# A change to a kernel

A Trainium2 kernel in raw Bass. Each change is traced through the code before it is run; then its result is given, and at the end why.

## The inputs

From the reference program:

~~~python
D_MODEL = 1024
BATCH = 1
SEQ = 512
DEPTH = 1
DEC_BATCH = 8
DEC_SEQ = 16
PAST_LEN = 256
CHUNK = 64
EPS = 1e-6
ROPE_BASE = 10000.0
RET_HEADS = 8
RET_DK = 64
RET_DV = 64
MLA_HEADS = 8
MLA_NOPE = 64
MLA_ROPE = 32
MLA_V = 64
MLA_Q_RANK = 256
MLA_KV_RANK = 256
Q_BLOCK = 128
RET_QK_W = RET_HEADS * RET_DK
RET_V_W = RET_HEADS * RET_DV
MLA_OUT_W = MLA_HEADS * MLA_V
MIX_W = RET_V_W + MLA_OUT_W
IN_COLS = 2 * RET_QK_W + 2 * RET_V_W + MLA_Q_RANK + MLA_KV_RANK + MLA_ROPE
PEER_HEADS = 8
PEER_N_KEYS = 128
PEER_N_EXPERTS = PEER_N_KEYS * PEER_N_KEYS
PEER_DK = 256
PEER_TOPK = 16
PEER_BLOCK = 256
kernel_name = 'hybrid_retention_mla_peer_stream'
_drawn_inputs = setup_inputs
def setup_inputs(seed: int = 0) -> dict:
    key = jax.random.key(seed)
    ks = jax.random.split(key, 20)
    f32 = jnp.float32
    def nrm(k, shape, scale):
        return jax.random.normal(k, shape, f32) * scale
    def gain(k, shape):
        return 1.0 + 0.02 * jax.random.normal(k, shape, f32)
    return {
        'x_prompt': nrm(ks[0], (BATCH, SEQ, D_MODEL), 1.0),
        'x_sample': nrm(ks[1], (DEC_BATCH, DEC_SEQ, D_MODEL), 1.0),
        'cache_mla_ckv': nrm(ks[2], (DEPTH, DEC_BATCH, PAST_LEN, MLA_KV_RANK), 1.0),
        'cache_mla_krope': nrm(ks[3], (DEPTH, DEC_BATCH, PAST_LEN, MLA_ROPE), 1.0),
        'state_retention': nrm(ks[4], (DEPTH, DEC_BATCH, RET_HEADS, RET_DK, RET_DV), 0.5),
        'ln1_w': gain(ks[5], (DEPTH, D_MODEL)),
        'w_in': nrm(ks[6], (DEPTH, D_MODEL, IN_COLS), D_MODEL ** -0.5),
        'ret_gn_w': gain(ks[7], (DEPTH, RET_V_W)),
        'mla_q_norm_w': gain(ks[8], (DEPTH, MLA_Q_RANK)),
        'mla_w_uq': nrm(ks[9], (DEPTH, MLA_Q_RANK, MLA_HEADS, MLA_NOPE + MLA_ROPE), MLA_Q_RANK ** -0.5),
        'mla_kv_norm_w': gain(ks[10], (DEPTH, MLA_KV_RANK)),
        'mla_w_uk': nrm(ks[11], (DEPTH, MLA_KV_RANK, MLA_HEADS, MLA_NOPE), MLA_KV_RANK ** -0.5),
        'mla_w_uv': nrm(ks[12], (DEPTH, MLA_KV_RANK, MLA_HEADS, MLA_V), MLA_KV_RANK ** -0.5),
        'w_o': nrm(ks[13], (DEPTH, MIX_W, D_MODEL), MIX_W ** -0.5),
        'ln2_w': gain(ks[14], (DEPTH, D_MODEL)),
        'peer_w_q': nrm(ks[15], (DEPTH, D_MODEL, PEER_HEADS * PEER_DK), D_MODEL ** -0.5),
        'peer_sub_keys': nrm(ks[16], (DEPTH, PEER_HEADS, 2, PEER_N_KEYS, PEER_DK // 2), (PEER_DK // 2) ** -0.5),
        'peer_u': nrm(ks[17], (DEPTH, PEER_N_EXPERTS, D_MODEL), D_MODEL ** -0.5),
        'peer_v': nrm(ks[18], (DEPTH, PEER_N_EXPERTS, D_MODEL), PEER_HEADS ** -0.5),
        'lnf_w': gain(ks[19], (D_MODEL,)),
    }
def setup_inputs(seed=0):
    import zlib
    import numpy as np
    out = dict(_drawn_inputs(seed))
    spreads = {}
    factors = {'ret_gn_w': 13.089,
     'mla_q_norm_w': 7.588,
     'mla_kv_norm_w': 2.736,
     'lnf_w': 22.76,
     'ln2_w': 13.378}
    for name, (base, spread) in spreads.items():
        noise = np.random.default_rng([zlib.crc32(name.encode()), seed]).standard_normal(out[name].shape)
        drawn = base * np.exp(spread * noise) if base else spread * noise
        out[name] = jnp.asarray(drawn.astype(out[name].dtype))
    for name, factor in factors.items():
        out[name] = (out[name] * factor).astype(out[name].dtype)
    return out
~~~

## The kernel

This version passes the check below. Parts that the changes do not touch are left out, as marked.

~~~python
from contextlib import ExitStack
import numpy as np
import concourse.bass as bass
from concourse import mybir
F32 = mybir.dt.float32
U32 = mybir.dt.uint32
ALU = mybir.AluOpType
ACT = mybir.ActivationFunctionType
AX_X = mybir.AxisListType.X
P = 128
D_MODEL = 1024
SEQ = 512
# ... lines 13 to 17 left out
HEADS = 8
HD = 64
ROPE = 32
RANK = 256
QD = HD + ROPE
IN_COLS = 4 * HEADS * HD + 2 * RANK + ROPE
PROMPT_TILES = SEQ // P
TILES = PROMPT_TILES + 1
SAMPLE = PROMPT_TILES
KD = D_MODEL // P
KEYS = 128
TOPK = 16
EXPERTS = KEYS * KEYS
HP = 2 * HEADS
PICKS = HEADS * TOPK
PARTS = 2
PART_PICKS = PICKS // PARTS
GROUP = 32
SHARE = P // GROUP
ITEMS = P // SHARE
NGROUPS = TILES * PICKS // GROUP
# ... lines 39 to 45 stand in the diff
OFF_CQ, OFF_CKV, OFF_KPE = 2048, 2304, 2560
MASKED = -1e30
LOWEST = -3.0e38
def boundary(t):
# ... lines 50 to 54 left out
    out = []
    for i, check in enumerate(checks):
# ... lines 57 to 65 stand in the diff
            + [("ret_norm", 0, 11), ("silu", 0, 14), ("stats", 0, 2), ("latents", 0, 4)]
            + [("turn_c", 0, 3), ("q_rope", 0, 4), ("q_nope", 0, 6), ("q_lat", 0, 6), ("q_lat", 1, 4)]
            + [("attend", i, attend) for i in range(HEADS + 3)]
            + [("values_up", 0, 11), ("turn_mix", 0, 4)]
            + [("w_o", i, 6) for i in range(4)]
            + [("residual", 0, 5), ("norm2", 0, 4), ("turn_x2", 0, 5)]
            + [("query", i, 7) for i in range(6)] + [("query", 6, 9), ("query", 7, 9), ("query", 8, 15)] + boundary(t))
DOTS = 2
UNITS = PICKS // DOTS
# ... lines 75 to 81 stand in the diff
    if t == 0:
        return [EARLY.count((step, i)) for step, i, _ in steps_of(t)]
    shares = [share for _, _, share in steps_of(t)]
    total = ENDS[t] - ENDS[t - 1]
    upto = [round(total * sum(shares[:i]) / sum(shares)) for i in range(len(shares) + 1)]
    return [after - before for before, after in zip(upto, upto[1:])]
def unit_span(t, step):
    before = (0, *ENDS)[t] + sum(slot_units(t)[:step])
# ... lines 90 to 92 left out
def group_at(number, later):
    g, at = divmod(number - later, GROUP_UNITS)
    return g - 1 if at == 0 and 1 <= g <= NGROUPS else None
# ... lines 96 to 135 left out
def build(nc, a, out):
    g_sample = [float(np.exp(v * DEC_SEQ)) for v in log_decay()]
    ctx = ExitStack()
    with ctx:
        def sb(name, shape, dt=F32):
            return ctx.enter_context(nc.sbuf_tensor(name, shape, dt))
        def sem(name):
            return ctx.enter_context(nc.semaphore(name))
# ... lines 144 to 146 left out
        WB = 3
        wblk = sb("wblk", [P, WB, D_MODEL])
        PJ, MIX, R = 0, 3072, 4096
# ... lines 150 to 166 left out
        ident = sb("ident", [P, P])
        ln1 = sb("ln1", [P, KD])
        ln2 = sb("ln2", [P, D_MODEL])
        lnf = sb("lnf", [P, D_MODEL])
# ... lines 171 to 175 left out
        ckvt = keys_all[:, 1024:2048].rearrange("p (k n) -> p k n", k=2)
        krt = keys_all[0:ROPE, 2048:2560]
# ... lines 178 to 184 stand in the diff
        pair_idx = sb("pair_idx", [P, 2, PICKS], U32)
        dots = sb("dots", [P, 2, GROUP])
        wgt = sb("wgt", [P, SHARE, GROUP])
        ssq1 = sb("ssq1", [P, TILES])
        rstd1 = sb("rstd1", [P, TILES])
        stat = sb("stat", [P, 64])
# ... lines 191 to 200 left out
        xt_pair = three(wv(R, 2 * D_MODEL), KD)
        stage = three(wv(R + 2 * D_MODEL, 2 * 512), 2)
# ... lines 203 to 205 left out
        pj = wv(PJ, IN_COLS)
# ... lines 207 to 250 left out
        bj = three(wv(MIX + 896, 128).bitcast(U32), HEADS)
        sm = [wv(R + 6144 + PART_PICKS * i, PART_PICKS) for i in range(8)]
# ... lines 253 to 259 stand in the diff
            return F[i][0:parts, :].rearrange("p (k n) -> p k n", k=8)
        xt_in, xs_in, consts_in, small_in = (sem("xt0_in"), sem("xt_pair_in")), (sem("xs0_in"), sem("xs_in")), (sem("consts0_in"), sem("consts_in")), sem("small_in")
# ... lines 262 to 273 left out
        xt_ok, mm_in, ev_in = sem("xt_ok"), sem("mm_in"), sem("ev_in")
        xt_pair_ok, ev_pj = sem("xt_pair_ok"), sem("ev_pj")
# ... lines 276 to 287 left out
        tr_p, ev_pt, mm_pv, ev_pv = sem("tr_p"), sem("ev_pt"), sem("mm_pv"), sem("ev_pv")
# ... lines 289 to 291 left out
        ms_2, root_2, x2_ok, tr_x2, ev_x2 = sem("ms_2"), sem("root_2"), sem("x2_ok"), sem("tr_x2"), sem("ev_x2")
        ev_pq, mm_ps, ev_ps = sem("ev_pq"), sem("mm_ps"), sem("ev_ps")
# ... lines 294 to 306 stand in the diff
        def pieces(t):
            return [(P * j, min(P, nkeys(t) - P * j)) for j in range((nkeys(t) + P - 1) // P)]
        block = ctx.enter_context(nc.Block())
        @block.sync
        def _(sp):
# ... lines 312 to 322 left out
            sp.wait_ge(mm_in, NIN)
# ... lines 324 to 338 left out
            for t in range(TILES):
                if t == SAMPLE:
                    sp.wait_ge(state_ok, SAMPLE)
# ... lines 342 to 358 left out
                sp.dma_start(hbuf[:, t % 2, :], a["x_all"][P * t:P * t + P, :]).then_inc(xres_in, 16)
                if t - 1 in PAIRED:
                    for i in range(2):
                        sp.wait_ge(stored[i], 48 * (t // 2 + 1))
                    sp.dma_start(pj, proj_d[t // 2]).then_inc(pj_in, 16)
                if t == SAMPLE - 1:
                    sp.wait_ge(ev_s, 2 * SAMPLE)
                    sp.dma_start(dmask[:, :, :], a["d_sample"]).then_inc(dmask_in, 16)
                if t == SAMPLE:
                    sp.wait_ge(new_ckv_out, 16)
                    for b in range(DEC_BATCH + 2):
                        if b < DEC_BATCH:
                            if b >= 2:
                                sp.wait_ge(mm_sc, SAMPLE * HEADS + b - 1)
# ... lines 373 to 375 left out
                        if b >= 2:
                            c = b - 2
                            if c >= 2:
                                sp.wait_ge(mm_pv, SAMPLE * HEADS + c - 1)
# ... lines 380 to 384 left out
                for i in range(KD + HP):
# ... lines 386 to 388 left out
                    src = a["w_o"][P * i:P * i + P, :] if i < KD else a["w_q"][i - KD]
                    sp.dma_start(wblk[:, n % WB, :], src).then_inc(wblk_in[n % WB], 16)
                    if t == SAMPLE - 1 and i == KD + 4:
                        sp.wait_ge(ev_pv, SAMPLE * HEADS)
                        sp.wait_ge(outs_done, 32 * SAMPLE)
                        for h in range(ST_BUFS):
                            sp.dma_start(st_buf[h], a["state"][h]).then_inc(st_landed[h], 16)
                if t in PAIRED:
                    for b in range(IN_BLOCKS):
                        n = block_base(t) + KD + HP + b
                        sp.wait_ge(wblk_used, n - WB + 1)
                        if b < IN_BLOCKS - 1:
                            dst, src = wblk[:, n % WB, :], a["w_in"][b // 4, :, D_MODEL * (b % 4):D_MODEL * (b % 4 + 1)]
                        else:
                            dst, src = wblk[:, n % WB, 0:KD * ROPE], a["w_in_pe"]
                        sp.dma_start(dst, src).then_inc(wblk_in[n % WB], 16)
                        if b == 1:
                            sp.wait_ge(mm_ps, 4 * (t + 1))
                            sp.dma_start(xt_pair, a["x_t"][:, :, P * (t + 1):P * (t + 3)]).then_inc(xt_in[1], 16)
# ... lines 408 to 412 left out
            sp.wait_ge(outs_done, 16 * (1 + SAMPLE + TILES))
# ... lines 414 to 416 left out
        def _(pool):
            for cb, buf in loads:
                if cb in (3, 4):
                    pool.wait_ge(mm_in, cb - 2)
                src = a["w_in"][cb] if cb < 5 else a["w_in_pe"]
                pool.dma_start(win[buf].rearrange("p k n -> p (k n)"), src).then_inc(win_in[buf], 16)
            nc.gpsimd.memset(spread_w[:, :, :], 0.0).then_inc(spread_zero, 1)
            pool.wait_ge(mm_in, NIN)
            pool.wait_ge(sq_done, TILES)
            def wait_slot(place):
                if place >= SLOTS:
                    table, n = slot_user[place - SLOTS]
                    if table == "u":
                        pool.wait_ge(dot_ok, n + 1)
                    else:
                        pool.wait_ge(rows_done, n + 1)
            def gather_u(n):
# ... lines 434 to 437 left out
                nc.gpsimd.indirect_dma_start(row_slot[u_place(n) % SLOTS], None, a["u"],
                                             bass.IndirectOffsetOnAxis(eidx[:, t % 2, pick:pick + 1], 0)
                                             ).then_inc(row_in[u_place(n) % SLOTS], 16)
            def gather_v(n):
                t, item = divmod(n, PICKS)
                if item % PART_PICKS == 0:
                    pool.wait_ge(idx_ok, SHARE * (n // PART_PICKS + 1))
                wait_slot(v_place(n))
                nc.gpsimd.indirect_dma_start(row_slot[v_place(n) % SLOTS], None, a["v"],
                                             bass.IndirectOffsetOnAxis(pair_idx[:, t % 2, item:item + 1], 0)
                                             ).then_inc(row_in[v_place(n) % SLOTS], 16)
# ... lines 449 to 454 left out
        def _(pe):
            mm, tr = nc.tensor.matmul, nc.tensor.transpose
            def project_first(cb, buf):
                pe.wait_ge(win_in[buf], 16 * (1 + (cb in (3, 4))))
                pe.wait_ge(xt_ok, KD)
                if cb >= 4:
                    pe.wait_ge(ev_in, cb - 3)
                for k in range(KD):
                    last = mm(banks[cb % 4][:, 0:width[cb]], xt[:, k, :], win[buf][:, k, :],
                              start=(k == 0), stop=(k == KD - 1))
                last.then_inc(mm_in, 1)
            for cb, buf in loads:
                project_first(cb, buf)
            pe.wait_ge(consts_in[0], 16 * 5)
            def project(t, b):
                p, cb = t // 2, b // 4
# ... lines 471 to 491 stand in the diff
                    dst = f4(g, HD)
                    for i in range(4):
                        last = tr(dst[:, i, :], qk[:, HD * (4 * g + i):HD * (4 * g + i + 1)], ident[:, :])
# ... lines 495 to 502 left out
            def ret_sums(t):
# ... lines 504 to 511 left out
                if t < SAMPLE:
                    if t >= 1:
                        pe.wait_ge(state_ok, t)
                        for h in range(HEADS):
                            last = mm(f8(3)[:, h, :], q_t[:, h, :], state[:, h, :], start=True, stop=True)
                        last.then_inc(mm_os, 1)
                    for h in range(HEADS):
                        last = mm(f8(0, HD)[:, h, :], kdec[:, HD * h:HD * h + HD], v[:, HD * h:HD * h + HD],
# ... lines 520 to 525 stand in the diff
                mm(F[h % 2][:, :], q_t[:, h, :], st_buf[h % ST_BUFS], start=True, stop=True).then_inc(mm_ss, 1)
                if h >= 1:
                    pe.wait_ge(ev_su, h)
                pe.wait_ge(vm_ok, h + 1)
                mm(F[3][0:HD, :], kdec[:, HD * h:HD * h + HD], vmask[h % 2].rearrange("p b e -> p (b e)"),
                   start=True, stop=True).then_inc(mm_su, 1)
            w4 = w_uq[:, :, :].rearrange("p k (h d) -> p k h d", h=HEADS)
            def turn_c(t):
# ... lines 534 to 538 left out
                for k in range(2):
                    tr(f4(2)[:, k, :], cqn[:, P * k:P * k + P], ident[:, :])
                    tr(f4(2)[:, 2 + k, :], kv_new[:, P * k:P * k + P], ident[:, :])
                tr(F[3][0:ROPE, 0:P], kpe, ident[:, :]).then_inc(tr_c, 1)
            def q_rope(t):
                pe.wait_ge(ev_c, t + 1)
                for k in range(2):
# ... lines 546 to 551 stand in the diff
                        last = mm(f4(1)[half, h // 2, :], w4[:, k, h, 0:HD], cq_t[:, k, :], start=(k == 0), stop=(k == 1))
                last.then_inc(mm_qn, 1)
            def q_lat(t, k):
# ... lines 555 to 593 left out
            def turn_probs(t, u):
# ... lines 595 to 598 left out
                for j, (lo, w) in enumerate(pieces(t)):
                    last = tr(F[2][0:w, P * j:P * j + P], prob[u % 2][:, lo:lo + w], ident[:, :])
                last.then_inc(tr_p, 1)
            def values(t, u):
                n = t * HEADS + u
                pe.wait_ge(ev_pt, n + 1)
                if t == SAMPLE:
                    pe.wait_ge(values_in[u % 2], 32 * (u // 2 + 1))
                if u >= 1:
                    pe.wait_ge(ev_pv, n)
                for k in range(2):
                    for j, (lo, w) in enumerate(pieces(t)):
                        if t < SAMPLE:
                            lhs = ckv[:, j, P * k:P * k + P]
                        else:
                            lhs = ca[u % 2][:, j, P * k:P * k + P] if j < 2 else ca_n[u % 2][:, P * k:P * k + P]
                        last = mm(F[3][:, P * k:P * k + P], lhs, prob_t[u % 2][0:w, P * j:P * j + P],
                                  start=(j == 0), stop=(j == len(pieces(t)) - 1))
                last.then_inc(mm_pv, 1)
            def values_up(t):
                pe.wait_ge(ev_pv, HEADS * (t + 1))
# ... lines 620 to 624 left out
            def turn_mix(t):
                pe.wait_ge(y_ok, t + 1)
                for g in range(2):
                    if g == 1:
                        pe.wait_ge(ev_mo, t + 1)
                    for i in range(4):
                        k = 4 * g + i
                        last = tr(f4(1 + g)[:, i, :], mix[:, P * k:P * k + P], ident[:, :])
                    last.then_inc(tr_mix, 1)
# ... lines 634 to 639 stand in the diff
                    for half, bank in ((0, 3), (1, 0)):
                        last = mm(F[bank][:, :], mix_t[:, k, :], wblk[:, n % WB, 512 * half:512 * half + 512],
                                  start=(k == 0), stop=(k == KD - 1), skip_group_check=True)
# ... lines 643 to 652 stand in the diff
                    pe.wait_ge(ev_x2, 2 * (t + 1))
                g = i // 2
                bank = 3 if g % 2 == 0 else 0
                if g >= 2 and i % 2 == 0:
                    pe.wait_ge(ev_pq, 4 * t + g - 1)
                for hp in (2 * i, 2 * i + 1):
                    n = block_base(t) + KD + hp
                    pe.wait_ge(wblk_in[n % WB], 16 * (n // WB + 1))
                    for k in range(KD):
                        last = mm(f4(bank)[:, hp % 4, :], wblk[:, n % WB, P * k:P * k + P], x2_t[:, k, :],
                                  start=(k == 0), stop=(k == KD - 1))
                    last.then_inc(wblk_used, 1)
            def key_scores(t, g):
# ... lines 666 to 668 left out
                if g >= 2:
                    pe.wait_ge(ev_ps, 4 * t + g - 1)
                for i in range(4):
                    hp = 4 * g + i
                    last = mm(f4(1 + g % 2)[:, i, :], pq_t[:, hp, :], subk[:, hp, :], start=True, stop=True)
# ... lines 674 to 690 stand in the diff
                    pe.wait_ge(y_done, t)
                else:
                    pe.wait_ge(ev_in, NIN)
                for c in range(2):
                    last = mm(acc[:, 512 * c:512 * c + 512], ident[:, :], hbuf[:, t % 2, 512 * c:512 * c + 512],
                              start=True, stop=False, skip_group_check=True)
                last.then_inc(sum_ok, 1)
            def add_row(q):
# ... lines 699 to 701 left out
                if i == 0:
                    pe.wait_ge(spread_ok, g + 1)
                pe.wait_ge(row_in[v_place(q) % SLOTS], 16 * (v_place(q) // SLOTS + 1))
                at = 256 * (i % 4) + ROPE * (i // 4)
                for c in range(2):
                    last = mm(acc[ROPE * (i % 4):ROPE * (i % 4) + ROPE, 512 * c:512 * c + 512],
                              spread_w[:, g % 2, at:at + ROPE], row_slot[v_place(q) % SLOTS][:, 512 * c:512 * c + 512],
# ... lines 709 to 715 stand in the diff
            def run_units(t, step):
                for number in unit_span(t, step):
                    unit(number)
            for t in range(TILES):
                for number, (step, i, _) in enumerate(steps_of(t)):
# ... lines 721 to 749 left out
                    elif step == "turn_x2":
                        turn_x2(t)
                    elif step == "query":
                        if i < HEADS:
                            query(t, i)
                        if i >= 2 and i % 2 == 0:
                            key_scores(t, i // 2 - 1)
                    elif step == "project":
# ... lines 758 to 763 stand in the diff
        @block.scalar
        def _(act):
# ... lines 766 to 777 left out
            for cb in range(NIN):
                act.wait_ge(mm_in, cb + 1)
                nc.scalar.activation(pj[:, 512 * cb:512 * cb + width[cb]], banks[cb % 4][:, 0:width[cb]], ACT.Copy,
                                     scale=rstd1[:, 0:1]).then_inc(ev_in, 1)
            def scale_pair(t):
                act.wait_ge(xt_in[1], 16 * (t // 2 + 1))
                for k in range(KD):
                    nc.scalar.activation(xt_pair[:, k, :], xt_pair[:, k, :], ACT.Copy, scale=ln1[:, k:k + 1]
                                         ).then_inc(xt_pair_ok, 1)
            def project(t, cb):
                p, w = t // 2, width[cb]
# ... lines 789 to 799 stand in the diff
                              ).then_inc(stored[cb % 2], 16)
            def turn_qk(t):
# ... lines 802 to 804 left out
                for g in range(4):
                    act.wait_ge(tr_qk, 4 * t + g + 1)
                    dst = (q_t, q_t, k_t, k_t)[g][:, 4 * (g % 2):4 * (g % 2) + 4, :]
                    copy(dst, f4(g, HD)).then_inc(ev_qk, 1)
                nc.scalar.activation(sgm, pj[:, OFF_G:OFF_G + 512], ACT.Exp, scale=-1.0).then_inc(eg_ok, 1)
# ... lines 810 to 814 left out
            def turn_c(t):
# ... lines 816 to 819 left out
                copy(rt, F[3][0:ROPE, 0:P]).then_inc(ev_c, 1)
            def q_nope(t):
                act.wait_ge(mm_qn, t + 1)
                copy(qn_t, f4(1)).then_inc(ev_qn, 1)
            def q_lat(t, k):
                if k == 0:
                    for g, bank in ((0, 3), (1, 0)):
                        act.wait_ge(tr_pe, 2 * t + g + 1)
                        spread_copy(t, qpe_t, slice(4 * g, 4 * g + 4), f4(bank, ROPE)).then_inc(ev_pe, 1)
                for g in range(2):
                    bank = ((1, 2), (3, 0))[k][g]
                    act.wait_ge(mm_ql, 4 * t + 2 * k + g + 1)
                    spread_copy(t, qlat[:, k, :, :], slice(g, HEADS, 2), f4(bank)).then_inc(ev_ql, 1)
            def exps(t, u):
# ... lines 834 to 838 left out
                nc.scalar.activation(prob[u % 2][:, 0:nk], F[u % 2][:, 0:nk], ACT.Exp, scale=SCALE,
                                     bias=stat[:, 24 + u % 2:25 + u % 2],
                                     accum_out=stat[:, 26 + u % 2:27 + u % 2]).then_inc(exp_ok, 1)
# ... lines 842 to 851 left out
            def copy_values(t, u):
                act.wait_ge(mm_pv, t * HEADS + u + 1)
                src = F[3][:, 0:256].rearrange("p (k n) -> p k n", k=2)
                if t < SAMPLE:
                    copy(olat[:, :, u, :], src).then_inc(ev_pv, 1)
                else:
# ... lines 858 to 860 left out
                    last.then_inc(ev_pv, 1)
            def values_up(t):
                act.wait_ge(mm_mo, t + 1)
                copy(mix[:, 512:1024], F[0][:, :]).then_inc(ev_mo, 1)
            def turn_mix(t):
                for g in range(2):
                    act.wait_ge(tr_mix, 2 * t + g + 1)
                    copy(mix_t[:, 4 * g:4 * g + 4, :], f4(1 + g)).then_inc(ev_mix, 1)
            def turn_x2(t):
                for g in range(2):
                    act.wait_ge(tr_x2, 2 * t + g + 1)
                    copy(x2_t[:, 4 * g:4 * g + 4, :], f4(1 + g)).then_inc(ev_x2, 1)
            def copy_queries(t, g):
# ... lines 874 to 876 left out
                copy(pq_t[:, 4 * g:4 * g + 4, :], f4(3 if g % 2 == 0 else 0)).then_inc(ev_pq, 1)
            def copy_key_scores(t, g):
                act.wait_ge(mm_ps, 4 * t + g + 1)
                copy(sc[:, 4 * g:4 * g + 4, :], f4(1 + g % 2)).then_inc(ev_ps, 1)
            def exp_gates(t, part):
                act.wait_ge(bd_ok, PARTS * t + part + 1)
                nc.scalar.activation(sm[1], sm[0], ACT.Exp).then_inc(be_ok, 1)
            def gelu(g):
                act.wait_ge(dot_ok, GROUP * (g + 1))
                nc.scalar.activation(dots[:, g % 2, :], dots[:, g % 2, :], ACT.Gelu).then_inc(gel_ok, 1)
            def fill(g):
                act.wait_ge(tr_w, g + 1)
                if g < 2:
                    act.wait_ge(spread_zero, 1)
                else:
# ... lines 892 to 898 stand in the diff
            def finish(t):
                act.wait_ge(rows_done, PICKS * (t + 1))
                if t >= 1:
                    act.wait_ge(y_out, 16 * t)
                nc.scalar.activation(ybuf[:, :], acc[:, :], ACT.Square, accum_out=stat[:, 36:37]).then_inc(sq_f, 1)
                act.wait_ge(ms_f, t + 1)
                nc.scalar.activation(stat[:, 38:39], stat[:, 37:38], ACT.Sqrt).then_inc(root_f, 1)
# ... lines 906 to 912 stand in the diff
            def run_units(t, step):
                for number in unit_span(t, step):
                    unit(number)
            for t in range(TILES):
                for number, (step, i, _) in enumerate(steps_of(t)):
                    if step == "turn_qk":
                        turn_qk(t)
                    elif step == "silu":
                        act.wait_ge(ms_gn, t + 1)
                        nc.scalar.activation(stat[:, 8:16], stat[:, 0:8], ACT.Sqrt).then_inc(root_gn, 1)
                    elif step == "latents":
                        act.wait_ge(ms_c, t + 1)
                        nc.scalar.activation(stat[:, 18:20], stat[:, 16:18], ACT.Sqrt).then_inc(root_c, 1)
# ... lines 926 to 942 left out
                    elif step == "norm2":
                        act.wait_ge(ms_2, t + 1)
                        nc.scalar.activation(stat[:, 31:32], stat[:, 30:31], ACT.Sqrt).then_inc(root_2, 1)
# ... lines 946 to 958 left out
                    elif step == "project":
                        if i % 4 == 3 or i == IN_BLOCKS - 1:
# ... lines 961 to 966 stand in the diff
        @block.vector
        def _(dve):
            v = nc.vector
            steps = [0]
            def link(ins):
                steps[0] += 1
                ins.then_inc(dve_step, 1)
                dve.wait_ge(dve_step, steps[0])
# ... lines 975 to 990 left out
            for k in range(KD):
                v.tensor_scalar(xt[:, k, :], xt[:, k, :], ln1[:, k:k + 1], None, ALU.mult).then_inc(xt_ok, 1)
# ... lines 993 to 1001 left out
            def rotate_qk(t):
                if t == 0:
                    dve.wait_ge(ev_in, NIN)
                elif t - 1 in PAIRED:
                    dve.wait_ge(picks_ok, PARTS * t)
                    dve.wait_ge(ev_pj, 12 * (t // 2 + 1))
                else:
                    dve.wait_ge(picks_ok, PARTS * t)
# ... lines 1010 to 1016 left out
            def ret_scores(t):
                if t == SAMPLE:
                    dve.wait_ge(dmask_in, 16)
                for g in range(2):
                    dve.wait_ge(mm_s, 2 * t + g + 1)
                    v.tensor_tensor(s_td[g], f4(g), dmask[:, 4 * g:4 * g + 4, :], ALU.mult).then_inc(ev_s, 1)
            def sample_state(h):
# ... lines 1024 to 1029 left out
                v.tensor_tensor(ost[0], f8(h % 2), row(q_sample[:, h, :], HD), ALU.mult).then_inc(ev_ss, 1)
# ... lines 1031 to 1033 left out
                v.scalar_tensor_tensor(st_buf[h % ST_BUFS], st_buf[h % ST_BUFS], g_sample[h], F[3][0:HD, :],
                                       ALU.mult, ALU.add).then_inc(ev_su, 1)
            def ret_norm(t):
# ... lines 1037 to 1039 left out
                else:
# ... lines 1041 to 1049 left out
                    else:
                        link(v.tensor_tensor(state[:, :, :], state[:, :, :], row(s_decay[:, :], HD), ALU.mult))
                        v.tensor_tensor(state[:, :, :], state[:, :, :], f8(0, HD), ALU.add).then_inc(state_ok, 1)
# ... lines 1053 to 1058 left out
                v.tensor_scalar(var, var, 1.0 / HD, EPS, ALU.mult, ALU.add).then_inc(ms_gn, 1)
            def silu(t):
# ... lines 1061 to 1070 left out
                v.tensor_tensor(mix[:, 0:512], ret_o, sgm, ALU.mult).then_inc(y_ok, 1)
# ... lines 1072 to 1080 left out
            def latents(t):
# ... lines 1082 to 1086 left out
                v.scalar_tensor_tensor(kv, pj[:, OFF_CKV:OFF_CKV + RANK], stat[:, 19:20], kvw[:, :],
                                       ALU.mult, ALU.mult).then_inc(c_ok, 1)
                rotate(kpe, pj[:, OFF_KPE:OFF_KPE + ROPE], ktmp, cos32[:, t, :], sin32[:, t, :], 1, ROPE // 2
                       ).then_inc(kpe_ok, 1)
            def maxima(t, u):
# ... lines 1092 to 1099 left out
                v.tensor_scalar(stat[:, 24 + u % 2:25 + u % 2], stat[:, 20 + u % 2:21 + u % 2], -SCALE, None,
                                ALU.mult).then_inc(nm_ok, 1)
            def normalise(t, u):
# ... lines 1103 to 1105 left out
                link(v.reciprocal(stat[:, 28 + u % 2:29 + u % 2], stat[:, 26 + u % 2:27 + u % 2]))
                v.tensor_scalar(prob[u % 2][:, 0:nk], prob[u % 2][:, 0:nk], stat[:, 28 + u % 2:29 + u % 2], None,
                                ALU.mult).then_inc(p_ok, 1)
            def residual(t):
                h = hbuf[:, t % 2, :]
                dve.wait_ge(wblk_used, block_base(t) + KD)
# ... lines 1112 to 1118 stand in the diff
                if t == 0:
# ... lines 1120 to 1126 stand in the diff
                    last = v.max(vals[:, i, 0:8], values_of(i))
                link(last)
# ... lines 1129 to 1149 left out
            def places(t, part):
# ... lines 1151 to 1153 left out
                place = bj[:, heads].rearrange("p h k -> p (h k)")
# ... lines 1155 to 1163 left out
            def gates(t, part):
# ... lines 1165 to 1169 left out
                dve.wait_ge(be_ok, PARTS * t + part + 1)
                link(v.tensor_reduce(stat[:, 48:48 + PART], three(sm[1], PART), AX_X, ALU.add))
                link(v.reciprocal(stat[:, 48:48 + PART], stat[:, 48:48 + PART]))
                v.tensor_tensor(three(gate[:, t % 2, cols], PART), three(sm[1], PART), row(stat[:, 48:48 + PART], TOPK),
                                ALU.mult).then_inc(picks_ok, 1)
            def key_top16(t, g):
                dve.wait_ge(ev_ps, 4 * t + g + 1)
                top16(range(4 * g, 4 * g + 4), lambda i: sc[:, i, :], tv, ti)
            def best(i):
                top16(range(2 * i, 2 * i + 2), lambda i: candf[:, i % PART, :], bv, bj)
            def turn_idx(t, part):
# ... lines 1181 to 1187 stand in the diff
            def weigh(g):
                t, at = divmod(g, PICKS // GROUP)
                cols = slice(GROUP * at, GROUP * at + GROUP)
                dve.wait_ge(gel_ok, g + 1)
                if g >= 1:
# ... lines 1193 to 1206 stand in the diff
                v.tensor_scalar(stat[:, 37:38], stat[:, 36:37], 1.0 / D_MODEL, EPS, ALU.mult, ALU.add
                                ).then_inc(ms_f, 1)
                dve.wait_ge(root_f, t + 1)
                link(v.reciprocal(stat[:, 39:40], stat[:, 38:39]))
                v.scalar_tensor_tensor(ybuf[:, :], acc[:, :], stat[:, 39:40], lnf[:, :],
                                       ALU.mult, ALU.mult).then_inc(y_done, 1)
            def unit(number):
                if group_at(number, 1) is not None:
# ... lines 1215 to 1285 left out
def kernel(**inputs):
# ... lines 1287 to 1295 left out
    arrays.update(
# ... lines 1297 to 1302 left out
        ln2=spread(x["ln2_w"][0]), lnf=spread(x["lnf_w"]),
# ... lines 1304 to 1307 left out
        w_o=con(x["w_o"][0]),
# ... lines 1309 to 1334 left out
~~~

## The check

Each version is built for the chip and then run in the instruction-level simulator with its race detector on. The run must end, and the outputs must be finite and agree with the reference within bounds. A version can fail by a data race, a semaphore race, a deadlock, NaN or inf, wrong values, a read of memory that it has not written, or a refusal by the build. The simulator fills memory that was never written with NaN and refuses most reads of bytes that still belong to an earlier tile. The race detector takes semaphore waits and drains, with what follows from them, as order. Queue order serves between TensorE's matmuls and transposes, except in the row-tile case below; on another engine it does not order a compute instruction's write after an earlier compute instruction's read, whatever the distance. It also counts as data races, when nothing orders them, two engines on one PSUM bank and 32-partition quadrant, reads included; two matmuls from different row tiles of one tiling mode into one bank and quadrant; and two Pool instructions in which different Q7 cores both read or both write the same 16 partitions, the cores being counted from each operand's start partition. A wait on an engine's compute instruction covers its earlier compute instructions. Most reads of SBUF or PSUM bytes last written under another tensor's name are refused, padding included.

## Change 1, to the kernel above

~~~diff
--- before.py
+++ after.py
@@ -39,7 +39,7 @@
 PAIRED = (0, 2)
 IN_BLOCKS = 21
 ST_BUFS = 5
-SLOTS = 15
+SLOTS = 16
 LAG = 16
 SCALE = float(QD) ** -0.5
 OFF_Q, OFF_K, OFF_V, OFF_G = 0, 512, 1024, 1536
@@ -57,9 +57,21 @@
         out.append(check)
         out += [("project", b, 4) for b in range(cuts[i], cuts[i + 1])]
     return out + [("turn_idx", 1, 2)] + [("project", b, 7) for b in range(cuts[-1], IN_BLOCKS)]
+WEIGHED_AT = {1: {("ret_sums", 0): 0, ("attend", 6): 1, ("query", 8): 2},
+              2: {("ret_sums", 0): 3, ("attend", 8): 4, ("turn_x2", 0): 5, ("project", 8): 6},
+              3: {("ret_sums", 0): 7, ("attend", 4): 8, ("w_o", 3): 9, ("query", 8): 10},
+              4: {("ret_sums", 0): 11, ("attend", 2): 12, ("w_o", 3): 13, ("query", 8): 14}}
+FIRST_LEFT = 15
 def block_base(t):
     return t * (KD + HP) + IN_BLOCKS * sum(s < t for s in PAIRED)
 def steps_of(t):
+    out = []
+    for step, i, share in stages_of(t):
+        out.append((step, i, share))
+        if (step, i) in WEIGHED_AT.get(t, {}):
+            out.append(("weigh", WEIGHED_AT[t][(step, i)], 1))
+    return out
+def stages_of(t):
     attend = (4, 5, 6, 8, 7)[t]
     states = [("state", i, 5) for i in range(HEADS)] if t == SAMPLE else []
     return ([("rotate", 0, 9), ("turn_qk", 0, 6), ("ret_scores", 0, 6), ("ret_sums", 0, 8)] + states
@@ -75,7 +87,7 @@
 GROUP_UNITS = GROUP // DOTS
 V_AFTER = GROUP_UNITS + LAG // DOTS
 ALL_UNITS = UNITS * TILES + V_AFTER
-ENDS = (17, 58, 122, 186, 250)
+ENDS = (17, 64, 131, 192, 254)
 EARLY = ((("pairs", 1), ("best", 3), ("places", 1), ("gates", 1))
          + tuple(("project", b) for b in range(IN_BLOCKS - 9, IN_BLOCKS)) + (("project", 14), ("project", 16), ("project", 18), ("project", 20)))
 def slot_units(t):
@@ -178,7 +190,7 @@
         st_buf = [keys_all[0:HD, 512 * i:512 * i + 512] for i in range(ST_BUFS)]
         state = sb("state", [HD, HEADS, HD])
         hbuf = sb("hbuf", [P, 2, D_MODEL])
-        xn2 = sb("xn2", [P, 2, D_MODEL])
+        xn2 = sb("xn2", [P, D_MODEL])
         ybuf = sb("ybuf", [P, D_MODEL])
         eidx = sb("eidx", [P, 2, PICKS], U32)
         gate = sb("gate", [P, 2, PICKS])
@@ -253,7 +265,16 @@
         eidx_f = [wv(R + 6656 + 256 * i, 256) for i in range(PARTS)]
         F = [ctx.enter_context(nc.psum_tensor(f"F{i}", [P, 512], F32)) for i in range(4)]
         acc = ctx.enter_context(nc.psum_tensor("acc", [P, D_MODEL], F32))
-        W = [ctx.enter_context(nc.psum_tensor(f"W{i}", [P, 512], F32)) for i in range(2)]
+        xps = ctx.enter_context(nc.psum_tensor("xps", [P, D_MODEL], F32))
+        def weigh_bank(g):
+            if g >= FIRST_LEFT:
+                return F[0][:, P * (g % 2):P * (g % 2) + P]
+            t, place = next((t, place) for t in WEIGHED_AT for place in WEIGHED_AT[t] if WEIGHED_AT[t][place] == g)
+            if place[0] == "attend":
+                return F[3][:, 256:256 + P]
+            return F[{"ret_sums": 1, "w_o": 1, "turn_x2": 3, "query": 0, "project": 2}[place[0]]][:, 0:P]
+        def weighed(t, step):
+            return next((g + 1 for place, g in WEIGHED_AT.get(t, {}).items() if place[0] in step), None)
         def f4(i, parts=P):
             return F[i][0:parts, :].rearrange("p (k n) -> p k n", k=4)
         def f8(i, parts=P):
@@ -294,13 +315,13 @@
         bd_ok, be_ok, picks_ok = sem("bd_ok"), sem("be_ok"), sem("picks_ok")
         eidx_f_ok, tr_idx, idx_ok = sem("eidx_f_ok"), sem("tr_idx"), sem("idx_ok")
         row_in = [sem(f"row_in{i}") for i in range(SLOTS)]
-        dot_ok, rows_done = sem("dot_ok"), sem("rows_done")
+        xps_ok, dot_ok, rows_done = sem("xps_ok"), sem("dot_ok"), sem("rows_done")
         gel_ok, wgt_ok, tr_w, spread_zero, spread_ok = (sem("gel_ok"), sem("wgt_ok"), sem("tr_w"),
                                                         sem("spread_zero"), sem("spread_ok"))
         sq_f, ms_f, root_f, y_done = sem("sq_f"), sem("ms_f"), sem("root_f"), sem("y_done")
         loads = [(0, 0), (1, 1), (2, 2), (3, 0), (4, 1), (5, 3)]
         NIN = len(loads)
-        banks = [acc[:, 0:512], acc[:, 512:1024], W[0][:, :], W[1][:, :]]
+        banks = [acc[:, 0:512], acc[:, 512:1024], xps[:, 0:512], xps[:, 512:1024]]
         width = [512] * 5 + [ROPE]
         def nkeys(t):
             return P * (t + 1) if t < SAMPLE else PAST + DEC_SEQ
@@ -471,21 +492,23 @@
                 n = block_base(t) + KD + HP + b
                 if b == 0:
                     pe.wait_ge(xt_pair_ok, KD * (p + 1))
-                if b % 4 == 0:
-                    if cb < 2:
-                        pe.wait_ge(ev_ps, 4 * t + 3 + cb)
-                    else:
-                        pe.wait_ge(ev_pj, 12 * p + 2 * (cb - 1))
+                    pe.wait_ge(ev_ps, 4 * (t + 1))
+                elif b % 4 == 0:
+                    pe.wait_ge(ev_pj, 12 * p + 2 * cb)
                 pe.wait_ge(wblk_in[n % WB], 16 * (n // WB + 1))
                 ks = range(2 * (b % 4), 2 * (b % 4) + 2) if cb < 5 else range(KD)
                 for i, k in enumerate(ks):
                     for tile in range(2):
-                        last = mm(F[2 * (cb % 2) + tile][:, 0:width[cb]], xt_pair[:, k, P * tile:P * tile + P],
+                        last = mm(F[tile][:, 0:width[cb]], xt_pair[:, k, P * tile:P * tile + P],
                                   wblk[:, n % WB, width[cb] * i:width[cb] * i + width[cb]],
                                   start=(k == 0), stop=(k == KD - 1), skip_group_check=True)
                 last.then_inc(wblk_used, 1)
             def turn_qk(t):
                 pe.wait_ge(qk_ok, t + 1)
+                if t >= 1:
+                    pe.wait_ge(idx_ok, SHARE * PARTS * t)
+                if t >= 2:
+                    pe.wait_ge(spread_ok, weighed(t - 1, ("query", "project")))
                 if t - 1 in PAIRED:
                     pe.wait_ge(ev_pj, 12 * (t // 2 + 1))
                 for g in range(4):
@@ -520,6 +543,8 @@
                                   start=True, stop=True)
                     last.then_inc(mm_up, 1)
             def sample_state(h):
+                if h == 1:
+                    pe.wait_ge(spread_ok, weighed(SAMPLE, ("ret_sums",)))
                 if h >= 2:
                     pe.wait_ge(ev_ss, h - 1)
                 pe.wait_ge(st_landed[h % ST_BUFS], 16 * (h // ST_BUFS + 1))
@@ -546,6 +571,8 @@
                     last = mm(F[0][:, 0:256], cq_t[:, k, :], w4[:, k, :, HD:QD], start=(k == 0), stop=(k == 1))
                 last.then_inc(mm_pe, 1)
             def q_nope(t):
+                if t >= 1:
+                    pe.wait_ge(spread_ok, weighed(t, ("ret_sums",)))
                 for h in range(HEADS):
                     half = slice(HD * (h % 2), HD * (h % 2) + HD)
                     for k in range(2):
@@ -634,6 +661,8 @@
             def w_o(t, i):
                 if i == 0:
                     pe.wait_ge(ev_mix, 2 * (t + 1))
+                    if t >= 1:
+                        pe.wait_ge(spread_ok, weighed(t, ("attend",)))
                 for k in (2 * i, 2 * i + 1):
                     n = block_base(t) + k
                     pe.wait_ge(wblk_in[n % WB], 16 * (n // WB + 1))
@@ -643,10 +672,12 @@
                     last.then_inc(wblk_used, 1)
             def turn_x2(t):
                 pe.wait_ge(x2_ok, t + 1)
+                if weighed(t, ("w_o",)):
+                    pe.wait_ge(spread_ok, weighed(t, ("w_o",)))
                 for g in range(2):
                     for i in range(4):
                         k = 4 * g + i
-                        last = tr(f4(1 + g)[:, i, :], xn2[:, t % 2, P * k:P * k + P], ident[:, :])
+                        last = tr(f4(1 + g)[:, i, :], xn2[:, P * k:P * k + P], ident[:, :])
                     last.then_inc(tr_x2, 1)
             def query(t, i):
                 if i == 0:
@@ -674,17 +705,15 @@
                 last.then_inc(mm_ps, 1)
             def turn_idx(t, part):
                 pe.wait_ge(eidx_f_ok, PARTS * t + part + 1)
-                if t >= 1:
-                    pe.wait_ge(idx_ok, SHARE * (PARTS * (t - 1) + part + 1))
                 for g in range(2):
-                    last = tr(W[1][:, 256 * part + P * g:256 * part + P * g + P], eidx_f[part][:, P * g:P * g + P],
+                    last = tr(F[3][:, 256 * part + P * g:256 * part + P * g + P], eidx_f[part][:, P * g:P * g + P],
                               ident[:, :])
                 last.then_inc(tr_idx, 1)
             def weigh(g):
                 pe.wait_ge(wgt_ok, g + 1)
-                if g >= 2:
+                if g > FIRST_LEFT:
                     pe.wait_ge(spread_ok, g - 1)
-                tr(W[0][:, P * (g % 2):P * (g % 2) + P], wgt[:, :, :].rearrange("p q k -> p (q k)"), ident[:, :]
+                tr(weigh_bank(g), wgt[:, :, :].rearrange("p q k -> p (q k)"), ident[:, :]
                    ).then_inc(tr_w, 1)
             def first_sum(t):
                 if t >= 1:
@@ -709,7 +738,7 @@
                               start=False, stop=False, skip_group_check=True)
                 last.then_inc(rows_done, 1)
             def unit(number):
-                if group_at(number, 6) is not None:
+                if group_at(number, 6) is not None and group_at(number, 6) >= FIRST_LEFT:
                     weigh(group_at(number, 6))
                 for n in rows_at(number):
                     add_row(n)
@@ -758,6 +787,8 @@
                         project(t, i)
                     elif step == "turn_idx":
                         turn_idx(t, i)
+                    elif step == "weigh":
+                        weigh(i)
                     run_units(t, number)
             for number in units_left():
                 unit(number)
@@ -789,11 +820,11 @@
                 act.wait_ge(wblk_used, block_base(t) + KD + HP + min(4 * cb + 4, IN_BLOCKS))
                 if t == 0 and cb == 0:
                     act.wait_ge(rstd1_ok, 2)
-                nc.scalar.activation(pj[:, 512 * cb:512 * cb + w], F[2 * (cb % 2)][:, 0:w], ACT.Copy,
+                nc.scalar.activation(pj[:, 512 * cb:512 * cb + w], F[0][:, 0:w], ACT.Copy,
                                      scale=rstd1[:, t + 1:t + 2]).then_inc(ev_pj, 1)
                 if 3 * p + cb // 2 > 0:
                     act.wait_ge(stored[cb % 2], 16 * (3 * p + cb // 2))
-                nc.scalar.activation(stage[:, cb % 2, 0:w], F[2 * (cb % 2) + 1][:, 0:w], ACT.Copy,
+                nc.scalar.activation(stage[:, cb % 2, 0:w], F[1][:, 0:w], ACT.Copy,
                                      scale=rstd1[:, t + 2:t + 3]).then_inc(ev_pj, 1)
                 act.wait_ge(ev_pj, 12 * p + 2 * cb + 2)
                 act.dma_start(proj_d[p, :, 512 * cb:512 * cb + w], stage[:, cb % 2, 0:w]
@@ -892,7 +923,7 @@
                     act.wait_ge(rows_done, ITEMS * (g - 1))
                 for q in range(SHARE):
                     part = slice(GROUP * q, GROUP * q + GROUP)
-                    src = W[0][part, P * (g % 2):P * (g % 2) + P].rearrange("p (j x) -> p j x", j=4)[:, :, q:ROPE:SHARE]
+                    src = weigh_bank(g)[part, :].rearrange("p (j x) -> p j x", j=4)[:, :, q:ROPE:SHARE]
                     dst = spread_w[part, g % 2, :].rearrange("p (j x) -> p j x", j=4)[:, :, q:256:ROPE + SHARE]
                     last = copy(dst, src)
                 last.then_inc(spread_ok, 1)
@@ -906,7 +937,7 @@
             def unit(number):
                 if group_at(number, 0) is not None:
                     gelu(group_at(number, 0))
-                if group_at(number, 6) is not None:
+                if group_at(number, 6) is not None and group_at(number, 6) >= FIRST_LEFT:
                     fill(group_at(number, 6))
                 if finish_at(number) is not None:
                     finish(finish_at(number))
@@ -961,6 +992,8 @@
                             project(t, i // 4)
                     elif step == "picks":
                         exp_gates(t, i)
+                    elif step == "weigh":
+                        fill(i)
                     run_units(t, number)
             for number in units_left():
                 unit(number)
@@ -1112,7 +1145,7 @@
                 dve.wait_ge(xres_in, 16 * (t + 1))
                 v.tensor_tensor(h[:, 0:512], h[:, 0:512], F[3][:, :], ALU.add)
                 link(v.tensor_tensor(h[:, 512:1024], h[:, 512:1024], F[0][:, :], ALU.add))
-                link(v.tensor_tensor_reduce(xn2[:, t % 2, :], h, h, 1.0, 0.0, ALU.mult, ALU.add, stat[:, 30:31]))
+                link(v.tensor_tensor_reduce(xn2[:, :], h, h, 1.0, 0.0, ALU.mult, ALU.add, stat[:, 30:31]))
                 v.tensor_scalar(stat[:, 30:31], stat[:, 30:31], 1.0 / D_MODEL, EPS, ALU.mult, ALU.add
                                 ).then_inc(ms_2, 1)
             def norm2(t):
@@ -1120,7 +1153,7 @@
                     dve.wait_ge(gains_in, 16 * 3)
                 dve.wait_ge(root_2, t + 1)
                 link(v.reciprocal(stat[:, 31:32], stat[:, 31:32]))
-                v.scalar_tensor_tensor(xn2[:, t % 2, :], hbuf[:, t % 2, :], stat[:, 31:32], ln2[:, :],
+                v.scalar_tensor_tensor(xn2[:, :], hbuf[:, t % 2, :], stat[:, 31:32], ln2[:, :],
                                        ALU.mult, ALU.mult).then_inc(x2_ok, 1)
             def top16(span, values_of, vals, idx):
                 for i in span:
@@ -1181,7 +1214,7 @@
                 dve.wait_ge(tr_idx, PARTS * t + part + 1)
                 for q in range(SHARE):
                     held = slice(GROUP * q, GROUP * q + GROUP)
-                    src = W[1][held, 256 * part:256 * part + 256].rearrange("p (g j x) -> p g j x", g=2, j=4)
+                    src = F[3][held, 256 * part:256 * part + 256].rearrange("p (g j x) -> p g j x", g=2, j=4)
                     dst = pair_idx[held, t % 2, PART_PICKS * part:PART_PICKS * part + PART_PICKS]
                     v.tensor_copy(dst.rearrange("p (g m j) -> p g j m", g=2, j=4), src[:, :, :, q:ROPE:SHARE]
                                   ).then_inc(idx_ok, 1)
@@ -1193,14 +1226,21 @@
                     dve.wait_ge(tr_w, g)
                 v.tensor_tensor(wgt[:, :, :], mid(dots[:, g % 2, :], SHARE), mid(gate[:, t % 2, cols], SHARE), ALU.mult
                                 ).then_inc(wgt_ok, 1)
+            def first_dot(t):
+                if t >= 1:
+                    dve.wait_ge(dot_ok, PICKS * t)
+                else:
+                    dve.wait_ge(ev_in, NIN)
+                v.tensor_copy(xps[:, :], xn2[:, :]).then_inc(xps_ok, 1)
+                dve.wait_ge(xps_ok, t + 1)
             def dot(n):
                 g, k = divmod(n, GROUP)
                 if n % PICKS == 0:
-                    dve.wait_ge(x2_ok, n // PICKS + 1)
+                    first_dot(n // PICKS)
                 at = u_place(n)
                 dve.wait_ge(row_in[at % SLOTS], 16 * (at // SLOTS + 1))
                 v.tensor_tensor_reduce(row_slot[at % SLOTS], row_slot[at % SLOTS],
-                                       xn2[:, n // PICKS % 2, :], 1.0, 0.0, ALU.mult, ALU.add,
+                                       xps[:, :], 1.0, 0.0, ALU.mult, ALU.add,
                                        dots[:, g % 2, k:k + 1]).then_inc(dot_ok, 1)
             def finish(t):
                 dve.wait_ge(sq_f, t + 1)
~~~

### Trace

1. Hunks in diff order.
 - `SLOTS` goes 15→16. `WEIGHED_AT` and `FIRST_LEFT` are new, and `steps_of` wraps `stages_of` and adds `weigh` steps of share 1.
 - `ENDS` becomes (17, 64, 131, 192, 254).
 - `xn2` loses its second buffer.
 - `W` becomes `xps`. `weigh_bank` and `weighed` are new, `xps_ok` is new, and `banks` is remapped.
 - PE `project` moves to F[0]/F[1] with new waits. `turn_qk`, `sample_state`, `q_nope`, `w_o` and `turn_x2` gain waits.
 - `turn_idx` moves to F[3]. PE `weigh` writes `weigh_bank(g)`, and `unit` weighs only g ≥ 15.
 - ACT `project` and `fill` read the moved banks.
 - DVE `residual` and `norm2` use the single `xn2`, `turn_idx` reads F[3], and `first_dot` copies `xn2` to `xps`, which `dot` reads.

2. Space. PSUM holds F (4 banks), acc (2) and xps (2), which is 8 in all. In SBUF `xn2` gives back 4 KiB, and one more 1024-wide fp32 row takes 4 KiB if the slots are separate rows; that allocation is left out. Net growth is zero.

3. `xps` operands. `tensor_copy(xps, xn2)` writes fp32 to PSUM from VectorE. `dot` then has one SBUF and one PSUM tensor input; the Trainium skill (PSUM) allows at most one tensor input from PSUM. Legal.

4. `xps` order. Does the first projection still hold these banks? `first_dot(0)` waits `ev_in` ≥ NIN = 6, so ScalarE has read them all. For t = 2 the wait is `dot_ok` ≥ 256, all dots of tiles 0 and 1. The `xps_ok` ≥ t+1 wait then orders the copy before the dots. The removed `x2_ok` wait is replaced by a chain: PE waited on `x2_ok`, and `key_top16` makes VectorE wait on `ev_ps`, which follows from it. This closes.

5. Single `xn2`: is tile t copied before `residual(t+1)` overwrites it? Tile t's first dot is unit 64t. Unit 64 is the first of slot 2 (64..130), and unit 128 is in slot 2 itself. Unit 192 is the first of slot 4, and 256 is in the leftovers. Each comes before the next residual. PE's reads in `turn_x2(t)` are covered because `residual(t+1)` waits on a later `wblk_used`.

6. `turn_idx` in F[3]. The next F[3] writer, `turn_qk(t)`, waits `idx_ok` ≥ 8t, and VectorE gives 4 increments per part and 8 per tile. The earlier F[3] query copies precede `ev_ps`. `project` now uses F[0]/F[1] only: b = 0 waits `ev_ps` ≥ 4(t+1), and cb = 1 waits `ev_pj` ≥ 12p+2, both copies of cb = 0. This closes.

7. Placement of weigh steps. gelu(g) runs in unit 16(g+1), and the group's first row comes at unit 16g+24 by `V_AFTER` = 24. A step `weigh(g)` therefore needs between 16(g+1)+1 and 16(g+1)+8 units before it. In slot 2 the shares up to `("attend", 8)` sum to 84+54 = 138, and up to `turn_x2` to 204, out of a total S that includes the partly left-out `boundary`. For g = 4 the upper limit of 88 units asks 67·138/S ≤ 24.5, so S ≥ 378. For g = 5 the lower limit of 97 asks S ≤ 420. The left-out lines decide S; no deadlock can be shown from print.

8. Who waits for each step-placed fill before its bank is reused?
 - ret_sums, F[1]: `q_nope` waits `spread_ok` ≥ weighed(t, ret_sums), and `sample_state(1)` does so for tile 4.
 - attend, F[3]: `w_o` waits for weighed(t, attend), for t = 2 a value of 5.
 - w_o, F[1]: `turn_x2` waits for tiles 3 and 4, with values 10 and 14.
 - query, F[0], and project, F[2]: `turn_qk(t)` waits for weighed(t-1, …), with values 3, 7 and 11 for t = 2, 3, 4.
 - turn_x2, F[3], g = 5: no call names `("turn_x2",)`. The next user has to be traced.

9. Tile 2 after `turn_x2`. PE's `weigh(5)` transposes into `F[3][:, 0:128]` and increments `tr_w` to 6. ScalarE's `fill(5)` waits `tr_w` ≥ 6 and reads those columns in four copies, then increments `spread_ok` to 6. PE's next step is `query(2, 0)`: g = 0 gives `bank = 3`, and hp = 0 gives `f4(3)[:, 0, :]`, which is again F[3] columns 0:128. Is this write held until `spread_ok` reaches 6?

10. Its waits are `ev_x2` ≥ 6 and `wblk_in`. On ScalarE the sixth `ev_x2` copy belongs to `turn_x2(2)`, issued before `fill(5)`, so it does not cover the fill. `wblk_in` comes from SP DMAs gated by `wblk_used`, a PE count. The `ev_pq` wait needs g ≥ 2. None of these follows from `fill(5)`.

11. Could a unit between the two steps supply the wait? `add_row` waits `spread_ok` ≥ 6 only at row 160, unit 104. With S ≥ 378, at most 64+36 = 100 units precede `weigh(5)`, and its own share of 1 adds at most one. Unit 104 is not reached; rows there belong to group 4 and need only `spread_ok` ≥ 5, at its first row. `first_sum` belongs to units near 88 and 152. Nothing there waits on the fill.

12. PE may therefore write F[3] while ScalarE still reads it, in the same bytes, the same bank and all quadrants. The Trainium skill (PSUM) says that two engines on one bank and quadrant at once raise a collision error and are not arbitrated.

13. Remaining places. Leftover groups alternate halves of F[0]: `weigh(16)` needs `wgt_ok` ≥ 17, hence gelu(16), which ScalarE issues after fill(15), so the fill is covered. For the attend placements, F[3] columns 256:384 share a bank with `values`, and the ordering through `ev_pt` and the attend bodies lies in left-out lines; it is not decided here.

14. Weighing. The unordered pair of step 9 exists on every schedule once slot 2 reaches `query(2, 0)`. A deadlock by unit placement is only possible and rests on unprinted shares. The forecast is a data race on F[3] between the transposed weights of group 5 and the first query matmul of tile 2.

Verdict before the run: it fails with a data race (chance of passing: 7 in 100).

### Result

The version failed with a data race.

~~~text
PsumBankConflict: PSUM bank conflict (core 0): PE WRITE(F3) and the earlier Activation READ(F3) both use PSUM bank 3, partitions 0-31, and nothing orders them: the earlier instruction is Activation instruction #133 and engine PE is only synchronized with Activation instructions through #131.
Prior Instruction I-10674 : ACT TensorCopy wait:S[mm_pv]>=12 out=[dt.float32@work_set+11328:[[12992, 128], [1024, 2], [1, 128]]] in=[dt.float32@F3_set:[[512, 128], [1, 256]]]  update:S[ev_pv]++1
Current Instruction I-6537 :  PE Matmult wait:S[wgt_ok]>=2 out=[dt.float32@F3_set+256:[[512, 128], [1, 128]]] in=[dt.float32@ident_set:[[128, 128], [1, 128]], dt.float32@wgt_set:[[128, 128], [1, 128]]] start_tensor_calc=True stop_tensor_calc=True is_transpose=True tile_size=(128, 128) tile_position=(0, 0)  update:S[tr_w]++1
~~~

## Trying a fix

PE's transpose carries `wgt_ok` >= 2 and writes F3 at column 256, so it is `weigh(1)` at `("attend", 6)` of tile 1. ScalarE's #133 waits `mm_pv` >= 12 = 8 + 3 + 1: `copy_values(1, 3)`. PE is ordered only through #131. `weigh` waits for `wgt_ok` alone, and the change's `F[3][:, 256:256 + P]` shares the bank of `values`. At place i the last values are likely head i - 3, so the repair must wait `ev_pv` >= 8t + i - 2, here 12, inside `weigh`. The reverse side is open too: the next `values`, head i - 2, writes F3 with no printed wait for the fill, and needs `spread_ok`. The same slip stands in `query(2, 0)`, which writes F3 after `weigh(5)` unguarded, as steps 9 to 11 show.

~~~diff
--- before.py
+++ after.py
@@ -632,4 +632,6 @@
                 if t == SAMPLE:
                     pe.wait_ge(values_in[u % 2], 32 * (u // 2 + 1))
+                if ("attend", u + 2) in WEIGHED_AT.get(t, {}):
+                    pe.wait_ge(spread_ok, WEIGHED_AT[t][("attend", u + 2)] + 1)
                 if u >= 1:
                     pe.wait_ge(ev_pv, n)
@@ -683,4 +685,6 @@
                 if i == 0:
                     pe.wait_ge(ev_x2, 2 * (t + 1))
+                    if weighed(t, ("turn_x2",)):
+                        pe.wait_ge(spread_ok, weighed(t, ("turn_x2",)))
                 g = i // 2
                 bank = 3 if g % 2 == 0 else 0
@@ -712,4 +716,8 @@
             def weigh(g):
                 pe.wait_ge(wgt_ok, g + 1)
+                for t in WEIGHED_AT:
+                    for (step, i), placed in WEIGHED_AT[t].items():
+                        if placed == g and step == "attend":
+                            pe.wait_ge(ev_pv, t * HEADS + i - 2)
                 if g > FIRST_LEFT:
                     pe.wait_ge(spread_ok, g - 1)
~~~

The `ev_pv` counts are 12, 22, 26 and 32. ScalarE ran #133 before PE's `weigh(1)`, hence ahead of `fill(1)`, so that wait closes no cycle. Each `spread_ok` wait follows its own transpose, and the fill needs only rows of group g - 2, already added. No space is added. The risk is a further fault behind this one: unprinted bank uses around `ret_sums` or attend in tile 4, or the unit placement of step 7. Chance of passing: 77 in 100.

The patched version deadlocked.

~~~text
DeadlockException: Deadlock detected!
simulate(): machine quiescent with 7 timeline(s) still parked — deadlock:
  Core 0: PE waits for DVE, DVE waits for ACT, ACT waits for PE.
  Core 0: PE is stuck at I-7504 (Matmult, kernel.py:724): wgt_ok (Sem231) is 5 and must be >= 6. DVE I-12762 (TensorTensor, kernel.py:1235) would add 1, but comes 1 instruction after I-12761, where DVE is stuck; 14 more instructions would add to it.
  Core 0: DVE is stuck at I-12761 (EventSemaphore, just before kernel.py:1235): gel_ok (Sem230) is 5 and must be >= 6. ACT I-10887 (Activation, kernel.py:925) would add 1, but comes 6 instructions after I-10881, where ACT is stuck; 14 more instructions would add to it.
[cut]
~~~

### A second try, on top of the first

The first fault is gone: `weigh(1)` passed, and a placement fault that it hid now shows. The message is cut after DVE's part. PE is in `weigh(5)` (`wgt_ok` 5, needs 6). DVE needs `gel_ok` 6 from `gelu(5)`. ScalarE is stuck 6 instructions before it, likely in `fill(5)`, waiting for `tr_w` from PE. `gelu(5)` is unit 96 and DVE's weigh unit 97, but `("turn_x2", 0)` comes too early; this is the lower limit of step 7: 67·204/S under 32.5, so S > 420. After `("query", 5)` the sum is 246, which reaches unit 97 and stays short of unit 104 for S from 408 to 492. There F[0] needs `ev_pq` >= 4t + 2 before the transpose and `spread_ok` >= 6 before `query(2, 6)`. `weighed` must take the largest match, or `turn_qk(3)` waits for 6 instead of 7.

~~~diff
--- before.py
+++ after.py
@@ -59,5 +59,5 @@
     return out + [("turn_idx", 1, 2)] + [("project", b, 7) for b in range(cuts[-1], IN_BLOCKS)]
 WEIGHED_AT = {1: {("ret_sums", 0): 0, ("attend", 6): 1, ("query", 8): 2},
-              2: {("ret_sums", 0): 3, ("attend", 8): 4, ("turn_x2", 0): 5, ("project", 8): 6},
+              2: {("ret_sums", 0): 3, ("attend", 8): 4, ("query", 5): 5, ("project", 8): 6},
               3: {("ret_sums", 0): 7, ("attend", 4): 8, ("w_o", 3): 9, ("query", 8): 10},
               4: {("ret_sums", 0): 11, ("attend", 2): 12, ("w_o", 3): 13, ("query", 8): 14}}
@@ -275,5 +275,5 @@
             return F[{"ret_sums": 1, "w_o": 1, "turn_x2": 3, "query": 0, "project": 2}[place[0]]][:, 0:P]
         def weighed(t, step):
-            return next((g + 1 for place, g in WEIGHED_AT.get(t, {}).items() if place[0] in step), None)
+            return max((g + 1 for place, g in WEIGHED_AT.get(t, {}).items() if place[0] in step), default=None)
         def f4(i, parts=P):
             return F[i][0:parts, :].rearrange("p (k n) -> p k n", k=4)
@@ -685,6 +685,6 @@
                 if i == 0:
                     pe.wait_ge(ev_x2, 2 * (t + 1))
-                    if weighed(t, ("turn_x2",)):
-                        pe.wait_ge(spread_ok, weighed(t, ("turn_x2",)))
+                if ("query", i - 1) in WEIGHED_AT.get(t, {}):
+                    pe.wait_ge(spread_ok, WEIGHED_AT[t][("query", i - 1)] + 1)
                 g = i // 2
                 bank = 3 if g % 2 == 0 else 0
@@ -720,4 +720,6 @@
                         if placed == g and step == "attend":
                             pe.wait_ge(ev_pv, t * HEADS + i - 2)
+                        elif placed == g and step == "query":
+                            pe.wait_ge(ev_pq, 4 * t + i // 2)
                 if g > FIRST_LEFT:
                     pe.wait_ge(spread_ok, g - 1)
~~~

With units 96 and 97 before the step, `gelu(5)` and DVE's weigh no longer wait on PE's transpose, and unit 104 still follows the fill. F[0] is guarded on both sides; `ev_pq` 10 is a copy that `key_scores(2, 1)` likely awaits already. The total of shares is unchanged. Left open are the placements of groups 6 to 14, above all `("project", 8)`, which rests on unprinted shares, and ScalarE's copy order in the query steps. Chance of passing: 72 in 100.

The patched version passed the check.

The run confirms the patched lines together; it was not run on a chip. The patch cures both faults. It gives up the `("turn_x2", 0)` placement, and PE's overlap with the fill before head i - 2's `values` and `query(2, 6)`. That `fill(5)` blocked and that S was at most 492 were guesses at left-out lines. No message named the reverse side, so whether `values` needed its `spread_ok` wait, or `ev_pt` already covers the fill, rests on left-out lines. The `ev_pq` waits were not tested alone; the one for `("query", 8)` may repeat a left-out one. `"turn_x2": 3` in `weigh_bank` is now unused and can go.

## Why change 1 failed

The deciding rule, from the message and the Trainium skill (PSUM), is that two engines may not be on one bank and quadrant at once, disjoint columns included. By that page a chip would be harmed: overlap raises `PSUM_COLLISION` and can corrupt the read. Not run. Before the change the transposed weights stood in `W[0]`, a tensor apart from F, so no attend step shared their bank.

The second fault breaks another rule: a step must not wait in an engine's program for work that another engine reaches only after it has waited for the result of that step, or of one behind it. For group 5 the transpose needs the gelu, whose unit ScalarE runs only after its own fill of that group, and the fill needs the transpose. Before the change the weigh and the fill stood in `unit` at offset 6, always behind the gelu at offset 0. The change tied groups 0 to 14 to named steps and lost that guarantee.

The trace in hindsight. The first result came from another pair than the forecast's: steps 9 to 12 named `fill(5)` against `query(2, 0)`. No run reached that pair: the first repair stopped in `weigh(5)` before `query(2, 0)`, and the patched version moves group 5 to F[0].

Step 8 is false: "attend, F[3]: `w_o` waits". The next F3 writer after `weigh(1)` is `values(1, 4)`, which had no `spread_ok` wait. Step 6 is false: "The next F[3] writer, `turn_qk(t)`". After part 0 it is `turn_idx(t, 1)`; whether the `eidx_f_ok` wait covers the part 0 reads rests on left-out lines. Step 13 says "halves of F[0]"; `P * (g % 2)` picks the first two quarters of its 512 columns, and nothing turns on it.

Step 13 left the attend placement undecided, though the printed waits of `weigh`, `values` and `copy_values` point to it. Step 7 had the right test for the second fault: its lower limit for group 5 asks S ≤ 420, and the deadlock is what a larger S gives. Step 14 called a deadlock by unit placement "only possible"; the race hid it.

To carry over. When a transpose moves from its own PSUM bank into one shared with a running pipeline, check at its exact place that PE is ordered after the other engine's last read of that bank in the same quadrants, whatever the columns, and that the next PE write there is ordered after the new reader. When the move also ties it to a named step, check that no engine must wait for that step, or for a later one of the same engine, before it runs the work that the step needs.
